# A change to a kernel

A Trainium2 kernel in raw Bass. Each change is traced through the code before it is run; then its result is given, and at the end why.

## The inputs

From the reference program:

~~~python
D_MODEL = 1024
BATCH = 1
SEQ = 256
DEPTH = 2
N_MIXERS = 2
Q_BLOCK = 128
ROPE_THETA = 10000.0
NORM_EPS = 1e-6
DIFF_HEAD_DIM = 64
DIFF_HEADS = D_MODEL // (2 * DIFF_HEAD_DIM)
DIFF_QK_WIDTH = DIFF_HEADS * 2 * DIFF_HEAD_DIM
DIFF_V_DIM = 2 * DIFF_HEAD_DIM
DIFF_V_WIDTH = DIFF_HEADS * DIFF_V_DIM
MLA_NOPE = 128
MLA_ROPE = 64
MLA_QK_DIM = MLA_NOPE + MLA_ROPE
MLA_V = 128
MLA_HEADS = D_MODEL // MLA_V
MLA_Q_LORA = 3 * D_MODEL // 8
MLA_KV_LORA = D_MODEL // 4
MLA_A_WIDTH = MLA_Q_LORA + MLA_KV_LORA + MLA_ROPE
N_GROUPS = 8
EXPERTS_PER_GROUP = 8
N_EXPERTS = N_GROUPS * EXPERTS_PER_GROUP
TOP_K = 2
EXPERT_FF = D_MODEL // 4
DEPTH_2 = 1
HEAD_DIM = 64
N_HEADS_SWA = D_MODEL // (2 * HEAD_DIM)
N_KV_SWA = max(1, N_HEADS_SWA // 4)
N_HEADS_FOX = D_MODEL // (2 * HEAD_DIM)
WINDOW = 128
BLOCK = 128
D_FF = ((8 * D_MODEL // 3 + 127) // 128) * 128
CONV_WIDTH = 3
EPS = 1e-6
NEG = -1e30
Q_A = N_HEADS_SWA * HEAD_DIM
KV_A = N_KV_SWA * HEAD_DIM
F_B = N_HEADS_FOX
def setup_inputs(seed=0):
    out = dict(first_inputs(seed))
    for name, value in second_inputs(seed + 1).items():
        if name != "x":
            out[name + "_2"] = value
    return out
def setup_inputs(seed=0):
    import zlib
    import numpy as np
    out = dict(_drawn_inputs(seed))
    spreads = {}
    factors = {'diff_lambda_k2': 4.106,
     'mla_q_a_norm': 5.603,
     'mla_kv_a_norm': 2.992,
     'mla_q_norm': 7.694,
     'mla_k_norm': 5.313,
     'moe_b_group': 3.882,
     'moe_b_expert': 3.93,
     'b_ada_2': 3.371,
     'g_attn_2': 7.717,
     'b_f_2': 3.42,
     'sinks_2': 170.309,
     'g_mlp_2': 4.803,
     'conv_b_2': 8.0}
    for name, (base, spread) in spreads.items():
        noise = np.random.default_rng([zlib.crc32(name.encode()), seed]).standard_normal(out[name].shape)
        drawn = base * np.exp(spread * noise) if base else spread * noise
        out[name] = __import__('jax').numpy.asarray(drawn.astype(out[name].dtype))
    for name, factor in factors.items():
        out[name] = (out[name] * factor).astype(out[name].dtype)
    return out
~~~

## The kernel

This version passes the check below. Parts that the changes do not touch are left out, as marked.

~~~python
import math
from contextlib import ExitStack
import numpy as np
import concourse.bass as bass
from concourse import mybir
ALU = mybir.AluOpType
ACT = mybir.ActivationFunctionType
F32 = mybir.dt.float32
I32 = mybir.dt.int32
AX = mybir.AxisListType.X
P = 128
S = 256
TT = S // P
D = 1024
# ... lines 15 to 18 left out
NB = 512
RING = 12
UNIT = 2048
# ... lines 22 to 28 left out
EXTRA = IN_BC + IN_A
KEPT_SLOTS = 16
SPARE = 2
AT_ONCE = RING + EXTRA + 1 + SPARE
# ... lines 33 to 37 left out
HEADS = 8
ROT = 64
# ... lines 40 to 45 left out
class Kind:
    def __init__(self, experts, cap):
        self.experts, self.cap, self.step = experts, cap, experts * (cap + 1)
PAIR, QUAD = Kind(2, CAP), Kind(4, NARROW)
PAIR_COL = 2 * QUAD.step
QUAD_COL = PAIR_COL + 2 * PAIR.step
def expert_tables():
    j, e, p = np.arange(P), np.arange(E), np.arange(P)
    rows = [j // k.cap * (k.cap + 1) + j % k.cap for k in (PAIR, QUAD)]
# ... lines 55 to 76 left out
    before = (np.arange(P)[:, None] < np.arange(P)[None, :]).astype(np.float32)
# ... lines 78 to 82 left out
def build(nc, t, out):
    with ExitStack() as ctx:
        def sb(name, shape, dt=F32):
            return ctx.enter_context(nc.sbuf_tensor(name, shape, dt))
        class Signal:
            def __init__(self, handle, base=0):
                self.sem, self.base = handle, base
# ... lines 90 to 94 left out
        def shared(kind, total):
            if kind not in counted_up:
                counted_up[kind] = [ctx.enter_context(nc.semaphore(kind)), 0]
            signal = Signal(*counted_up[kind])
            counted_up[kind][1] += total
            return signal
        X = sb("X", [P, TT, D])
        hn = sb("hn", [P, TT, D])
        hT = sb("hT", [P, DC, S])
        ring = sb("ring", [P, RING, UNIT])
        A = sb("A", [P, 8192])
        BC = sb("BC", [P, 10240])
# ... lines 107 to 115 left out
        ident, ones, before = at["ident"], at["ones"], at["before"]
# ... lines 117 to 144 left out
        half = stat[:, 368:384]
        bank = [ctx.enter_context(nc.psum_tensor(f"bank{i}", [P, NB], F32)) for i in range(8)]
# ... lines 147 to 150 left out
        unit_done = sem("unit_done")
        dve_step, pool_step = sem("dve_step"), sem("pool_step")
        class Steps:
            def __init__(self, signal):
                self.count_sem, self.n, self.eng = signal, 0, None
# ... lines 156 to 160 left out
        units = []
        cursor, filled, held = [0], [0] * AT_ONCE, [None] * AT_ONCE
        multiplied = []
        def take(s, view=None, src=None, spread=None):
# ... lines 165 to 169 left out
        def plan(view, src, spread=None):
            cursor[0] += 1
            return take((cursor[0] - 1) % RING, view, src, spread)
        def done_with(u):
            return unit_done(multiplied[u])
# ... lines 175 to 183 left out
        def slot(u):
            s = units[u][2]
            if s < RING:
                return ring[:, s, :]
            s -= RING
            if s > EXTRA:
                return spare_slots[:, s - EXTRA - 1, :]
            if s == EXTRA:
                return X[:, :, :].rearrange("p t d -> p (t d)")
            return BC[:, s * UNIT:(s + 1) * UNIT] if s < IN_BC else A[:, (s - IN_BC) * UNIT:(s - IN_BC + 1) * UNIT]
        def load_unit(sp, u):
            view, src, s, nth, earlier = units[u]
# ... lines 196 to 198 left out
        def unit_here(pe, u):
            pe.wait_ge(*unit_full[units[u][2]](16 * units[u][3]))
        class Stage:
            tensor = vector = scalar = gpsimd = sync = staticmethod(lambda eng: None)
        def norm_stage(tile_ready, gain, shift=None, extra=(), late_root=False, half_rows=None):
# ... lines 204 to 208 left out
            turned, out_v, out_a = shared("norm_turned", 2 * TT), shared("norm_out_v", 4 * TT), shared("norm_out_a", 4 * TT)
# ... lines 210 to 235 left out
            def turn(pe, tt):
                if late_root:
                    tile_ready(pe, tt)
                else:
                    pe.wait_ge(*scaled(tt + 1))
                rows = X if late_root else hn
                for c in range(DC):
                    i = nc.tensor.transpose(bank[4 + 2 * tt + c // 4][:, (c % 4) * P:(c % 4 + 1) * P],
                                            rows[:, tt, c:D:DC], ident)
                    if c % 4 == 3:
                        i.then_inc(turned.sem, 1)
            def evac(eng, tt, scalar):
# ... lines 248 to 272 left out
        def close_tensor(pe, products, norm):
            products.product(pe, 0)
            norm.turn(pe, 0)
            products.product(pe, 1)
        def close_vector(dve, products, norm, first_added=True):
            if not first_added:
                products.add(dve, 0, 0)
            products.add(dve, 0, 1)
            norm.scale(dve, 0)
            products.add(dve, 1, 0)
            norm.evac(dve, 0, 0)
            products.add(dve, 1, 1)
            norm.scale(dve, 1)
            norm.evac(dve, 1, 0)
# ... lines 287 to 290 left out
        def close_vector_late(dve, products, norm):
            products.add(dve, 0, 1)
            products.add(dve, 1, 0)
            norm.evac(dve, 0, 0)
            products.add(dve, 1, 1)
            norm.evac(dve, 1, 0)
# ... lines 297 to 316 left out
        def close_tensor_short(pe, products, norm, warm=0):
# ... lines 318 to 327 left out
        class OutStage:
            def __init__(self, blocks, add_to, heads_norm=None, gain=None, by_channel=False):
                self.blocks, self.add_to, self.heads_norm, self.gain = blocks, add_to, heads_norm, gain
                self.by_channel, turns = by_channel, 0 if by_channel else TT
                self.summed, self.added = shared("block_summed", 2), shared("block_added", 2 * TT)
                self.turned = shared("turn_done", 2 * turns)
                self.out_v, self.out_a = shared("turn_out_v", turns), shared("turn_out_a", turns)
            def channel(self, tt, c):
                return hn[:, tt, c * P:(c + 1) * P] if self.by_channel else hT[:, c, tt * P:(tt + 1) * P]
            def turn_bank(self, tt, g):
                return bank[((2, 3), (5, 7))[tt][g]]
            def turn_heads(self, pe, tt, g, heads_ready):
                heads_ready(pe, tt, g)
                for k in range(4):
                    c = 4 * g + k
                    i = nc.tensor.transpose(self.turn_bank(tt, g)[:, k * P:(k + 1) * P], hn[:, tt, c * P:(c + 1) * P], ident)
                i.then_inc(self.turned.sem, 1)
            def evac_heads(self, eng, tt, g):
                eng.wait_ge(*self.turned(2 * tt + g + 1))
# ... lines 347 to 356 left out
                i.then_inc((self.out_v if g else self.out_a).sem, 1)
            def heads_in(self, pe, tt, c):
                if self.by_channel:
                    self.heads_ready(pe, tt, c)
                    return
                pe.wait_ge(*(self.out_v if c >= 4 else self.out_a)(tt + 1))
            def pieces(self, pe, first, last):
                for k in range(first, last):
# ... lines 365 to 368 left out
                    u, view = self.blocks[n][1][g][0:2]
# ... lines 370 to 372 left out
                    if c == DC - 1:
                        i.then_inc(self.summed.sem, 1)
            def product(self, pe, n):
                for u, view, cn, _ in self.blocks[n][1]:
# ... lines 377 to 382 left out
                    i.then_inc(unit_done.sem, 1)
            def add(self, dve, tt, n):
                if tt == 0:
                    dve.wait_ge(*self.summed(n + 1))
                else:
                    dve.wait_ge(*done_with(self.blocks[n][1][-1][0]))
                self.add_to(tt, n, bank[2 * (1 - tt) + n][:, :]).then_inc(self.added.sem, 1)
            def ready(self, eng, tt):
                eng.wait_ge(*self.added(2 * (tt + 1)))
            def tensor(self, pe, i, heads_ready):
                if self.by_channel:
                    self.heads_ready = heads_ready
                    counts = (0, 0, 0, 0, 0, 1, 2, 2, 2, 1, 2, 1, 2, 1, 1, 1)
                    self.pieces(pe, sum(counts[:i]), sum(counts[:i + 1]))
                    return
                if self.heads_norm:
# ... lines 399 to 402 left out
                    counts = (2, 2, 0, 2, 2, 2, 1, 1)
                else:
# ... lines 405 to 407 left out
                    counts = (0, 2, 2, 2, 2, 2, 2, 2)
# ... lines 409 to 413 left out
            def tensor_end(self, pe, heads_ready):
                if self.by_channel:
                    return
                self.pieces(pe, self.left, 2 * DC)
                self.turn_heads(pe, 1, 1, heads_ready)
            def scalar(self, act, i):
                if self.by_channel:
                    return
                if i == (HEADS - 1 if self.heads_norm else HEADS):
                    self.evac_heads(act, 0, 0)
                if i == 2 * HEADS - 1:
                    self.evac_heads(act, 1, 0)
            def vector(self, dve, i):
                if self.heads_norm:
                    if i in (HEADS - 2, 2 * HEADS - 2):
                        self.heads_norm(dve, i // HEADS, 0)
                    if i == HEADS + 1:
                        self.heads_norm(dve, 0, 1)
                if i == (HEADS + 2 if self.heads_norm else HEADS) and not self.by_channel:
                    self.evac_heads(dve, 0, 1)
                if i == 2 * HEADS - 1:
                    self.add(dve, 0, 0)
            def vector_end(self, dve):
                if self.heads_norm:
# ... lines 438 to 443 stand in the diff
            copied = shared("product_copied", TT * len(blocks))
            def ps(n, tt):
                return bank[sbanks[2 * (n % 2) + tt]]
            def last_unit(n):
                return blocks[n][1][-1][0]
            def tensor(pe):
                for n, (w, parts) in enumerate(blocks):
# ... lines 451 to 454 left out
                    total = sum(p[2] for p in parts)
                    for tiles in ([(0,), (1,)] if n == 0 else [(0, 1)]):
                        if n == 0 and not column:
                            ready(pe, tiles[0])
                        seen = 0
                        for u, view, cn, keep in parts:
# ... lines 461 to 478 left out
                            if tiles[-1] == 1:
                                i.then_inc((unit_done if not keep else kept[0]).sem, 1)
# ... lines 481 to 487 left out
            def block_ready(eng, n):
                if n in kept_of:
                    eng.wait_ge(*kept[0](kept_of[n]))
                else:
                    eng.wait_ge(*done_with(last_unit(n)))
            def drain(eng):
                for n, (w, parts) in enumerate(blocks):
                    block_ready(eng, n)
                    for tt in range(TT):
                        evac(eng, n, tt, ps(n, tt)[:, 0:w]).then_inc(copied.sem, 1)
# ... lines 498 to 501 left out
        def square_units(w, ncols, order="(p c)", kc=DC, per=4, col0=0, nb=NB):
            src = w.rearrange("(p c) n -> p c n", c=kc) if order == "(p c)" else w.rearrange("(c p) n -> p c n", p=P)
            blocks = []
            for n0 in range(0, ncols, nb):
                wd = min(nb, ncols - n0)
                parts = []
                for c0 in range(0, kc, per):
                    cn = min(per, kc - c0)
                    def view(a, wd=wd, cn=cn):
                        return a[:, 0:cn * wd].rearrange("p (c n) -> p c n", c=cn)
                    u = plan(view, src[:, c0:c0 + cn, col0 + n0:col0 + n0 + wd])
                    parts.append((u, view, cn, False))
                blocks.append((wd, parts))
            return blocks
        def turn_stage(name, ready, jobs, by=None, fill_ready=None, banks=(4, 5), signal="turn_done"):
# ... lines 517 to 519 left out
            turned, out_v, out_a = (shared(signal, len(fills)), shared("turn_out_v", by_scalar.count(False)),
                                    shared("turn_out_a", by_scalar.count(True)))
            def left(eng, f):
                (eng.wait_ge(*(out_a if by_scalar[f] else out_v)(by_scalar[0:f + 1].count(by_scalar[f]))))
            def tensor(pe, first=0, last=len(fills)):
                if first == 0:
                    ready(pe)
                for f in range(first, last):
# ... lines 528 to 535 left out
                    i.then_inc(turned.sem, 1)
            def evac(eng, scalar, first, last):
                for f, fill in enumerate(fills):
                    if by_scalar[f] != scalar or not first <= f < last:
                        continue
                    eng.wait_ge(*turned(f + 1))
# ... lines 542 to 551 left out
                    i.then_inc((out_a if scalar else out_v).sem, 1)
            def vector(dve, first=0, last=len(fills)):
                evac(dve, False, first, last)
            def scalar(act, first=0, last=len(fills)):
                evac(act, True, first, last)
            def done(eng):
                eng.wait_ge(*out_v(by_scalar.count(False)))
                eng.wait_ge(*out_a(by_scalar.count(True)))
# ... lines 560 to 562 left out
        def attention_stage(name, ready, heads, scale, bias, out, filler=None, mix=False, sink=0, squares=None,
                            turned_in=pT, heads_ready=None, beside=None, scores_first=False,
# ... lines 565 to 569 left out
            by_channel = out.by_channel
            scored, masked, maxed = (shared("head_scored", maps * items), shared("head_masked", maps * items),
                                     shared("head_maxed", TT * sink))
            exped, mixed, turned = (shared("head_exped", items), shared("head_mixed", items if mix or by_channel else 0),
                                    shared("head_turned", items))
            copied, summed, stored = (shared("head_copied", items), shared("head_summed", items),
# ... lines 576 to 581 left out
            turn_bank, out_bank = bank[4], bank[6]
            def scores(i, m):
                return bank[(0, 1, 5)[i % 3] if maps == 1 else ((0, 1), (5, 7))[i % 2][m]]
            def tensor(pe):
# ... lines 586 to 600 left out
                def turn(i):
                    tt, h, w = place(i)
                    pe.wait_ge(*(mixed if mix or by_channel else exped)(i + 1))
                    if i >= 1:
                        pe.wait_ge(*copied(i))
                    for m in range(outs):
                        for j in range(tt + 1):
                            x = nc.tensor.transpose(turn_bank[:, m * w + j * P:m * w + (j + 1) * P],
                                                    SC[:, i % 3, m, j * P:(j + 1) * P], ident)
                    x.then_inc(turned.sem, 1)
# ... lines 611 to 776 left out
        def start_sync(sp):
# ... lines 778 to 783 left out
            view, src = units[0][0:2]
# ... lines 785 to 814 left out
        first = sem("first")
# ... lines 816 to 890 left out
        def rope_vector(dve):
            for n in range(4):
                for tt in range(TT):
# ... lines 894 to 900 left out
                    t2 = rot1[:, 1, :].rearrange("p (g d) -> p g d", d=ROT)
# ... lines 902 to 909 left out
        def rope_gpsimd(pool):
            for j in range(8):
# ... lines 912 to 914 left out
                nc.gpsimd.tensor_tensor(stat[:, b:b + 8], stat[:, 96:104], half[:, 0:8], ALU.pow).then_inc(p1_rs.sem, 1)
# ... lines 916 to 923 left out
        class Conditioning:
            def __init__(self, g, at_bank, spread=DC):
                self.g, self.bank, self.units, self.spread = g, bank[at_bank], [], spread
                self.copied, self.stored = shared("mod_copied", 1), shared("mod_stored", 16)
                self.formed, self.n = shared("sum_formed", spread), 0
            def plan(self, n):
                w = t["w_ada_2"].rearrange("(p c) n -> p c n", c=DC)
                for c in range(len(self.units), len(self.units) + n):
                    self.units.append(plan(lambda a: a, w[:, c, self.g * UNIT:(self.g + 1) * UNIT],
                                           self.formed(c + 2) if c < self.spread - 1 else None))
            def vector(self, dve, n):
                for c in range(self.n, self.n + n):
                    u = self.units[c]
                    unit_here(dve, u)
                    if c == 0:
                        i = nc.vector.tensor_scalar(slot(u), slot(u), cond_c[:, 0:1], None, ALU.mult)
                    else:
                        dve.wait_ge(*self.formed(c))
                        i = nc.vector.scalar_tensor_tensor(out=slot(u), in0=slot(u), scalar=cond_c[:, c:c + 1],
                                                           in1=slot(self.units[c - 1]), op0=ALU.mult, op1=ALU.add)
                    i.then_inc(self.formed.sem, 1)
                self.n += n
            def tensor(self, pe, first, last):
                for c in range(first, last):
                    u = self.units[c]
                    if c == self.spread - 1:
                        pe.wait_ge(*self.formed(self.spread))
                        rows = ones[:, 0:32]
                    else:
                        unit_here(pe, u)
                        rows = cond_c[:, c:c + 1].broadcast_to([P, 32])
# ... lines 955 to 957 left out
                    i.then_inc(unit_done.sem, 1)
            def scalar(self, act):
                act.wait_ge(*done_with(self.units[-1]))
                if self.g > 0:
                    act.wait_ge(*self.stored(0))
                nc.scalar.activation(modrow[:, :], self.bank[:, :], ACT.Copy).then_inc(self.copied.sem, 1)
                act.wait_ge(*self.copied(1))
                act.dma_start(mod_dram[self.g * UNIT:(self.g + 1) * UNIT].rearrange("(q n) -> q n", q=4),
                              modrow[0:P:32, :]).then_inc(self.stored.sem, 16)
            def bank_read(self, eng):
                eng.wait_ge(*self.copied(1))
            def ready(self, eng):
                eng.wait_ge(*self.stored(16))
        cond1, cond2, cond3 = Conditioning(0, 3), Conditioning(1, 3, 5), Conditioning(2, 3)
        cond1.plan(DC)
        class LastValues:
            def __init__(self):
                src = w_in.rearrange("(p c) n -> p c n", c=DC)
                self.units = [take(RING + EXTRA + 1 + g, self.view, src[:, 4 * g:4 * g + 4, 3072 - NB:3072]) for g in range(2)]
                self.first, self.copied = shared("head_summed", 1), shared("product_copied", TT)
            def view(self, a):
                return a.rearrange("p (c n) -> p c n", c=4)
# ... lines 980 to 983 left out
            def first_tile(self, pe):
# ... lines 985 to 989 left out
                i.then_inc(self.first.sem, 1)
            def second_tile(self, pe, i):
                for c in ((0, 1) if i == 0 else (i + 1,)):
                    x = self.product(1, c)
                    if c % 4 == 3:
                        x.then_inc(unit_done.sem, 1)
            def copy(self, act, tt):
                if tt == 0:
                    act.wait_ge(*self.first(1))
                else:
                    act.wait_ge(*done_with(self.units[1]))
# ... lines 1001 to 1026 left out
        def sub_norm(dve, tt, g):
            first = HEADS * tt + 4 * g
            dve.wait_ge(*n_rs(first + 4))
            o = hn[:, tt, 4 * g * P:(4 * g + 4) * P].rearrange("p (h d) -> p h d", d=P)
            nc.vector.tensor_tensor(o, o, stat[:, 80 + first:84 + first].unsqueeze(2).broadcast_to([P, 4, P]),
                                    ALU.mult).then_inc(n_out.sem, 1)
        def sub_gpsimd(pool):
            for i in range(TT * HEADS):
# ... lines 1035 to 1037 left out
                nc.gpsimd.tensor_tensor(stat[:, 80 + i:81 + i], ss, half[:, 0:1], ALU.pow).then_inc(n_rs.sem, 1)
        def add_x(tt, n, ps):
            xs = X[:, tt, n * NB:(n + 1) * NB]
            return nc.vector.tensor_tensor(xs, xs, ps, ALU.add)
        def hT_lhs(c, tt):
            return hT[:, c, tt * P:(tt + 1) * P]
        o1 = OutStage(square_units(t["diff_w_out"][0], D, order="(c p)"), add_x, sub_norm, subln)
        a1 = attention_stage("a1", a1_ready, [diff_head(h) for h in range(HEADS)], ROT ** -0.5, causal_bias, o1,
# ... lines 1046 to 1052 stand in the diff
            gain = gains[:, 1, layer, :]
            table_in, logits, gexp, gexp_in = (shared("table_in", 48), shared("logits", 1), shared("gexp", 2),
                                               shared("gexp_in", 1))
            router_in = shared("picked", 2)
            picked, rows_spread = shared("picked", 1), shared("picked", 1)
            counted, ranked = shared("counted", 2), shared("ranked", 1)
# ... lines 1059 to 1069 left out
            summed, added = shared("moe_summed", 3), shared("moe_added", 4)
# ... lines 1071 to 1146 left out
            def tensor(pe):
# ... lines 1148 to 1235 left out
                def block(b, m, kind, following, i=None):
                    n, u0 = kind.experts, base + m
                    def here(u):
                        s, nth = units[u][2:4]
# ... lines 1240 to 1295 left out
                with pe.If(over > 0):
# ... lines 1297 to 1299 left out
                    with pe.Fori(0, E) as e:
                        with pe.Fori(0, WINDOWS) as k:
# ... lines 1302 to 1321 left out
                            for tt in range(TT):
                                for nb in range(2):
                                    nc.tensor.matmul(bank[2 * tt + nb][:, :], f_share_at[:, tt * P:(tt + 1) * P],
                                                     f_rows_at[:, nb * NB:(nb + 1) * NB], start=False, stop=False,
                                                     skip_group_check=True)
# ... lines 1327 to 1339 left out
            def vector(dve):
# ... lines 1341 to 1371 left out
                def columns():
# ... lines 1373 to 1394 left out
                def tokens(b, nth=2):
                    dve.wait_ge(*gathered(2 * b + nth))
                    nc.vector.tensor_tensor(xg[:, 0:4, :], TOKENS[0][:, :].rearrange("p (c n) -> p c n", c=4),
                                            gain[:, 0:4].unsqueeze(2).broadcast_to([P, 4, P]), ALU.mult).then_inc(tokens_v.sem, 1)
# ... lines 1399 to 1506 left out
                with dve.If(over > 0):
# ... lines 1508 to 1527 left out
                    with dve.Fori(0, E) as e:
                        with dve.Fori(0, WINDOWS) as k:
# ... lines 1530 to 1538 left out
                            nc.vector.tensor_tensor(xg[:, :, 0:CAP], SIDE[0][:, :].rearrange("p (c n) -> p c n", c=DC),
                                                    gain.unsqueeze(2).broadcast_to([P, DC, CAP]), ALU.mult).then_inc(f_x.sem, 1)
# ... lines 1541 to 1546 left out
                            nc.vector.tensor_copy(f_rows_at[:, NB:D], SIDE[1][0:CAP, :]).then_inc(f_rows.sem, 1)
            def scalar(act):
# ... lines 1549 to 1555 left out
                nc.scalar.activation(stat[:, 9:10], half[:, 0:1], ACT.Copy).then_inc(f_down.sem, 1)
                def tokens(b, nth=1):
                    act.wait_ge(*gathered(2 * b + nth))
                    for c in range(4, DC):
                        i = nc.scalar.activation(xg[:, c, :], TOKENS[1][:, (c - 4) * P:(c - 3) * P], ACT.Identity,
                                                 scale=gain[:, c:c + 1])
                    i.then_inc(tokens_a.sem, 1)
# ... lines 1563 to 1565 left out
                def block(b, m, kind, following, i=None):
# ... lines 1567 to 1573 left out
                    nc.scalar.activation(yrow[:, NB:D], SIDE[1][:, :], ACT.Copy).then_inc(rows_a.sem, 1)
# ... lines 1575 to 1587 left out
            def sync(sp):
                def load(m, w, expert, i=None):
                    u = base + m
                    s, earlier = units[u][2], units[u][4]
                    if earlier is not None and i is None:
                        sp.wait_ge(*earlier)
                    elif earlier is not None:
                        sp.wait_ge(earlier[0], i * (12 * PER) + earlier[1])
                    expert_src = w[bass.ds(expert, 1), :, :].rearrange("e (p c) n -> p (e c n)", p=P)
                    sp.dma_start(slot(u), expert_src).then_inc(unit_full[s].sem, 16)
# ... lines 1598 to 1608 left out
                def last_halves(m, place):
                    n = QUAD.experts
                    numbers = [sp.value_load(order_i[0:1, place + q:place + q + 1], min_val=0, max_val=E - 1) for q in range(n)]
                    load_block(m, QUAD, numbers, (1,))
                    for half in range(2):
                        for q in range(n):
                            s, earlier = units[base + m + 2 * n + q][2], units[base + m + 2 * n + q][4]
                            if half == 0:
                                sp.wait_ge(*earlier)
                            src = down_w[bass.ds(numbers[q], 1), :, :].rearrange("e (p c) n -> p (e c) n", p=P)
                            dst = slot(base + m + 2 * n + q).rearrange("p (c n) -> p c n", c=2)
                            sp.dma_start(dst[:, :, half * NB:(half + 1) * NB], src[:, :, half * NB:(half + 1) * NB]
                                         ).then_inc((unit_full[s] if half else first_halves).sem, 16)
                def load_fixed(m):
                    expert, part = m // 12 * PER + m % PER, m % 12 // PER
                    load(m, (gate_w, up_w, down_w)[part], expert)
                if spare_first:
                    for m in range(KEPT_SLOTS, KEPT_SLOTS + SPARE):
# ... lines 1627 to 1633 stand in the diff
                    free(sp)
                    load_fixed(m)
                for m in ring_first:
                    load_fixed(m)
                if not spare_first:
                    for m in range(KEPT_SLOTS, KEPT_SLOTS + SPARE):
                        load_fixed(m)
                for m, free in at_once[1]:
                    free(sp)
                    load_fixed(m)
                x_free(sp)
# ... lines 1645 to 1650 stand in the diff
                load_fixed(AT_ONCE - 1)
                sp.wait_ge(*ordered(1))
                first_numbers = numbers_of(PAIR, 0)
                for m in range(AT_ONCE, 2 * 3 * PER):
                    load_fixed(m)
# ... lines 1656 to 1658 left out
                with sp.Fori(0, LOOPED) as i:
# ... lines 1660 to 1686 left out
            def tile_done(eng, tt):
                eng.wait_ge(*added(tt + 3))
            st.tensor, st.vector, st.scalar, st.gpsimd, st.sync = tensor, vector, scalar, gpsimd, sync
            def half_rows(eng, tt, nb):
                if nb == 0:
                    eng.wait_ge(*added(tt + 1))
                    return X[:, tt, 0:NB]
                eng.wait_ge(*summed(tt + 2))
# ... lines 1695 to 1723 left out
        def latent_gpsimd(pool):
            pool.wait_ge(*pe_zeroed(1))
            for k, (a, b) in enumerate(a_parts):
# ... lines 1727 to 1729 left out
                nc.gpsimd.tensor_tensor(r, r, half[:, 0:TT], ALU.pow).then_inc(a_rs.sem, 1)
# ... lines 1731 to 1789 left out
        def heads_gpsimd(pool):
            for j in range(len(l_items)):
# ... lines 1792 to 1794 left out
                nc.gpsimd.tensor_tensor(l_stat(j, 84), mean, half[:, 0:TT * L_HEADS], ALU.pow).then_inc(l_rs.sem, 1)
# ... lines 1796 to 1865 left out
        def rotary_zero_gpsimd(pool):
            m1.ready(pool, 1)
            pool.wait_ge(*n2.rooted(TT))
            nc.gpsimd.memset(BC[ROT:P, 16 * S:32 * S], 0.0).then_inc(pe_zeroed.sem, 1)
        def latents_ready(pe):
            pe.wait_ge(*pe_zeroed(1))
        def latent_head(h):
            pairs = [(lambda tt, x=x: x[:, h, 0, tt * P:(tt + 1) * P], lambda k0, k1, x=x: x[:, h, 1, k0:k1])
# ... lines 1874 to 1880 stand in the diff
        def rows_turned(eng):
            t4.ready(eng)
# ... lines 1883 to 1889 stand in the diff
        MOD = (0, 1, 3, 4)
        def load_columns(pool, k):
            m = MOD[k]
            pool.dma_start(modc[:, k, :], mod_dram[m * D:(m + 1) * D].rearrange("(p c) -> p c", c=DC)
                           ).then_inc(mod_in.sem, 16)
            pool.dma_start(b_cols[:, k, :], t["b_ada_2"][m * D:(m + 1) * D].rearrange("(p c) -> p c", c=DC)
                           ).then_inc(mod_in.sem, 16)
        def conditioning_gpsimd(pool):
            cond1.ready(pool)
            cond2.ready(pool)
# ... lines 1900 to 1904 left out
        def conditioning_vector(dve):
            dve.wait_ge(*mod_in(16 * 6))
            dv.done(nc.vector.tensor_tensor(modc[:, 0:3, :], modc[:, 0:3, :], b_cols[:, 0:3, :], ALU.add))
            scale_column(0).then_inc(mod_ready.sem, 1)
            dve.wait_ge(*mod_ready(1))
# ... lines 1910 to 1938 left out
        class SplitValues:
            def __init__(self):
                self.unit = z_unit(VB)
                self.first, self.copied = shared("head_summed", 1), shared("product_copied", TT)
# ... lines 1943 to 1947 left out
            def first_tile(self, pe):
# ... lines 1949 to 1952 left out
                i.then_inc(self.first.sem, 1)
            def second_tile(self, pe, k):
                for c in (2 * k, 2 * k + 1):
                    i = self.product(1, c)
                if c == DC - 1:
                    i.then_inc(unit_done.sem, 1)
            def copy(self, act, tt):
                if tt == 0:
                    act.wait_ge(*self.first(1))
                else:
                    act.wait_ge(*done_with(self.unit))
# ... lines 1964 to 1970 left out
        def channel_block(pe, f, b):
# ... lines 1972 to 1977 left out
            if f == 0 or b == 1:
                i.then_inc(unit_done.sem, 1)
# ... lines 1980 to 1992 left out
            def tensor(self, pe, i):
                if i < 4:
                    f = 5 + i // 2
                    if i % 2 == 0:
                        z_left(pe, f - 4 if f == 5 else 4)
                    if i == 0:
                        cond3.bank_read(pe)
                    channel_block(pe, f, i % 2)
                elif i < HEADS:
                    split_values.second_tile(pe, i - 4)
                elif i == HEADS:
                    pe.wait_ge(*split_values.copied(TT))
            def scalar(self, act, i):
                if i == 0:
                    channels_evac(act, 5)
                if i == HEADS - 2:
                    split_values.copy(act, 1)
            def vector(self, dve, i):
                if i == 2:
                    channels_evac(dve, 6)
# ... lines 2013 to 2017 left out
        forget_keys = ForgetKeys()
# ... lines 2019 to 2048 left out
        def forget_vector(dve):
# ... lines 2050 to 2059 left out
            nc.vector.tensor_tensor(f_log, f_low, f_abs, ALU.subtract).then_inc(fx_ready.sem, 1)
# ... lines 2061 to 2098 left out
        def head_pair(h):
# ... lines 2100 to 2103 left out
            def values(kt, m):
                at_col = VA + ROT * k0 if h < SWA_PAIRS else VB + P * (h - SWA_PAIRS) + ROT * m
                return z[:, kt, at_col:at_col + ROT]
            return [part(0), part(1)], values
        bias_ready = sem("bias_ready")
        pT3 = BC[:, 14 * S:20 * S]
# ... lines 2110 to 2134 left out
        gate_rows = [BC[:, 6144:6144 + D], A[:, 5632:5632 + D]]
        gate_bias = [BC[:, 7168:7168 + D], BC[:, 6144:6144 + D]]
        scratch = [(pT[:, 0:NB], A[:, 7568:7568 + NB]), (BC[:, 7168:7168 + NB], BC[:, 7680:7680 + NB])]
        g_fin = A[:, 0:D]
        fin_in = sem("fin_in")
        def gate_gpsimd(pool, k):
            m = (2, 5)[k]
            pool.dma_start(gate_rows[k], mod_dram[m * D:(m + 1) * D].partition_broadcast(P)).then_inc(gate_in[k].sem, 16)
            pool.dma_start(gate_bias[k], t["b_ada_2"][m * D:(m + 1) * D].partition_broadcast(P)).then_inc(gate_in[k].sem, 16)
# ... lines 2144 to 2146 left out
        def gated(k):
            def add(tt, n, ps):
                xs = X[:, tt, n * NB:(n + 1) * NB]
                product = scratch[k][n]
                dv.done(nc.vector.tensor_tensor(product, ps, gate_rows[k][:, n * NB:(n + 1) * NB], ALU.mult))
                return nc.vector.tensor_tensor(xs, xs, product, ALU.add)
# ... lines 2153 to 2159 stand in the diff
        up_src = t["w_up_2"].rearrange("(p c) n -> p c n", c=DC)
        down_src = t["w_down_2"].rearrange("(c p) n -> p c n", p=P)
        up_units = [[plan(lambda a: a.rearrange("p (c n) -> p c n", c=DC), up_src[:, :, c0 + j * 256:c0 + (j + 1) * 256])
                     for c0 in (DFF, 0)] for j in range(PAIRS)]
        down_units = [plan(lambda a: a.rearrange("p (c n) -> p c n", c=2), down_src[:, 2 * j:2 * j + 2, :])
# ... lines 2165 to 2177 left out
        token_sums = [hn[:, k // 2, k % 2 * NB:(k % 2 + 1) * NB].rearrange("p (c s) -> p c s", c=4) for k in range(4)]
# ... lines 2179 to 2199 left out
        def form_sums(dve, j):
# ... lines 2201 to 2206 left out
            b11, b12, b21, b22 = (weight_part(j, c, n) for c in range(2) for n in range(2))
# ... lines 2208 to 2215 left out
            nc.vector.tensor_tensor(t4s, t2s, b21, ALU.subtract).then_inc(down_formed.sem, 1)
# ... lines 2217 to 2255 left out
        def thirds_gpsimd(pool):
            pool.wait_ge(*cw_turned3(1))
            for j in range(1, PAIRS):
                if j >= 3:
                    pool.wait_ge(*done_with(up_units[j - 2][1]))
# ... lines 2261 to 2265 left out
        def mlp_tensor(pe):
# ... lines 2267 to 2327 left out
            def multiply(out, j, rows, columns):
                return nc.tensor.matmul(out[:, :], rows, columns, start=(j == 0), stop=(j == PAIRS - 1))
# ... lines 2330 to 2368 left out
        def mlp_vector(dve):
# ... lines 2370 to 2386 left out
            def rows(j, b, tt):
# ... lines 2388 to 2494 left out
        def last_gpsimd(pool):
# ... lines 2496 to 2498 left out
            nc.gpsimd.tensor_tensor(r, r, half[:, 0:1], ALU.pow).then_inc(last_rs.sem, 1)
# ... lines 2500 to 2502 left out
            nc.gpsimd.tensor_tensor(r, r, half[:, 0:1], ALU.pow).then_inc(last_rs.sem, 1)
        def last_scale(dve, k):
# ... lines 2505 to 2511 left out
            nc.vector.tensor_tensor(hn[:, 0, :], X[:, 0, :], g_fin, ALU.mult).then_inc(gained.sem, 1)
# ... lines 2513 to 2520 left out
        def _(sp):
# ... lines 2522 to 2530 left out
            for k, (tt, a, b) in enumerate(((1, 0, D), (0, 0, NB), (0, NB, D))):
                sp.wait_ge(*result(k + 1))
                sp.dma_start(out[0, tt * P:(tt + 1) * P, a:b], hn[:, tt, a:b]).then_inc(final_out.sem, 16)
            sp.wait_ge(*final_out(16 * 3))
# ... lines 2535 to 2593 left out
        def _(dve):
            dv.eng = dve
            nc.vector.memset(pT[:, 0:NB], 0.0).then_inc(cleared.sem, 1)
            for tt in range(TT):
                n1.evac(dve, tt, 0)
# ... lines 2599 to 2602 left out
            close_vector_late(dve, o1, m1.norm)
            m1.vector(dve)
            close_vector_halves(dve, m1, n2)
            fold_rope(1)
            cond2.vector(dve, 2)
            t3.vector(dve, 0, 2)
            cond2.vector(dve, 1)
            t3.vector(dve, 2)
# ... lines 2611 to 2617 stand in the diff
            gate_vector(dve, 0)
            a3.vector(dve)
            last_column_vector(dve)
            close_vector(dve, o3, n4)
            mlp_vector(dve)
        @block.tensor
        def _(pe):
# ... lines 2625 to 2629 left out
            n1.turn(pe, 0)
# ... lines 2631 to 2635 left out
            close_tensor(pe, o1, m1.norm)
            m1.tensor(pe)
            close_tensor_short(pe, m1, n2)
            pa.tensor(pe)
            pq.tensor(pe)
# ... lines 2641 to 2647 stand in the diff
            channels_tensor(pe)
            z_left(pe, 1)
            cond3.tensor(pe, DC - 1, DC)
            a3.tensor(pe)
            close_tensor(pe, o3, n4)
            mlp_tensor(pe)
INPUTS = ["x", "attn_norm", "ffn_norm", "diff_w_in", "diff_q_norm", "diff_k_norm", "diff_lambda_q1",
          "diff_lambda_k1", "diff_lambda_q2", "diff_lambda_k2", "diff_subln", "diff_w_out", "mla_w_a",
          "mla_q_a_norm", "mla_kv_a_norm", "mla_w_qb", "mla_w_kvb", "mla_q_norm", "mla_k_norm", "mla_w_out",
# ... lines 2657 to 2675 left out
~~~

## The check

Each version is built for the chip and then run in the instruction-level simulator with its race detector on. The run must end, and the outputs must be finite and agree with the reference within bounds. A version can fail by a data race, a semaphore race, a deadlock, NaN or inf, wrong values, a read of memory that it has not written, or a refusal by the build. The simulator fills memory that was never written with NaN and refuses most reads of bytes that still belong to an earlier tile.

## Change 1, to the kernel above

~~~diff
--- before.py
+++ after.py
@@ -438,6 +438,134 @@
                     self.heads_norm(dve, 1, 1)
                 if not self.by_channel:
                     self.evac_heads(dve, 1, 1)
+        class FastOutStage(OutStage):
+            T1, T3, T2, S3, T4_FIRST, S1, S2, S4, T4 = 2, 4, 6, 7, 8, 9, 10, 11, 12
+            TILE_READY = (8, 9)
+            def __init__(self, w, add_to, spare_unit):
+                src = w.rearrange("(c p) n -> p c n", p=P)
+                self.units = {}
+                for g, n in ((0, 1), (0, 0), (1, 1), (1, 0)):
+                    self.units[g, n] = plan(self.view, src[:, 4 * g:4 * g + 4, n * NB:(n + 1) * NB])
+                self.add_to, self.heads_norm, self.gain, self.by_channel = add_to, None, None, False
+                self.summed, self.added, self.formed = (shared("block_summed", 3), shared("block_added", 9),
+                                                        shared("sum_out", 12))
+                self.turned = shared("turn_done", 2 * TT)
+                self.out_v, self.out_a = shared("turn_out_v", TT), shared("turn_out_a", TT)
+                self.first_sum = self.view(spare_unit)
+            def view(self, a):
+                return a.rearrange("p (c n) -> p c n", c=4)
+            def weights(self, g, n):
+                return self.view(slot(self.units[g, n]))
+            def tokens(self, tt, g):
+                return hT[:, 4 * g:4 * g + 4, tt * P:(tt + 1) * P]
+            def token_sum(self, k):
+                return hn[:, k // 2, k % 2 * NB:(k % 2 + 1) * NB].rearrange("p (c s) -> p c s", c=4)
+            def turn_bank(self, tt, g):
+                return bank[((2, 3), (7, 5))[tt][g]]
+            def multiply(self, b, rows, columns, first=0, last=4, onto=False):
+                for c in range(first, last):
+                    i = nc.tensor.matmul(bank[b][:, :], rows[:, c, :], columns[:, c, :], start=(c == 0 and not onto),
+                                         stop=(c == 3), skip_group_check=onto)
+                return i
+            def early(self, pe, first, last):
+                for k in range(first, last):
+                    g = k // 4
+                    self.heads_in(pe, 0, 4 * g)
+                    unit_here(pe, self.units[g, 0])
+                    i = self.multiply(2 + g, self.tokens(0, g), self.weights(g, 0), k % 4, k % 4 + 1)
+                    if k % 4 == 3:
+                        i.then_inc(self.summed.sem, 1)
+            def tensor(self, pe, i, heads_ready):
+                if i == HEADS:
+                    self.turn_heads(pe, 0, 0, heads_ready)
+                    self.turn_heads(pe, 0, 1, heads_ready)
+                counts = (0, 2, 1, 1, 1, 1, 1, 1)
+                if i >= HEADS:
+                    self.early(pe, sum(counts[:i - HEADS]), sum(counts[:i - HEADS + 1]))
+                if i == HEADS + 5:
+                    self.turn_heads(pe, 1, 0, heads_ready)
+            def tensor_end(self, pe, heads_ready):
+                pe.wait_ge(*self.formed(self.S3))
+                self.multiply(0, self.token_sum(0), self.weights(0, 1), 0, 2)
+                self.turn_heads(pe, 1, 1, heads_ready)
+                self.multiply(0, self.token_sum(0), self.weights(0, 1), 2, 4).then_inc(unit_done.sem, 1)
+            def close_tensor(self, pe, norm):
+                pe.wait_ge(*self.formed(self.S1))
+                self.multiply(1, self.token_sum(1), self.first_sum).then_inc(self.summed.sem, 1)
+                pe.wait_ge(*self.formed(self.T4))
+                pe.wait_ge(*self.added(1))
+                self.multiply(2, self.token_sum(2), self.weights(0, 0), onto=True).then_inc(unit_done.sem, 1)
+                pe.wait_ge(*self.added(4))
+                self.multiply(1, self.token_sum(3), self.weights(1, 1), onto=True).then_inc(unit_done.sem, 1)
+                self.multiply(0, self.tokens(1, 1), self.weights(1, 0), 0, 2, onto=True)
+                norm.turn(pe, 0)
+                self.multiply(0, self.tokens(1, 1), self.weights(1, 0), 2, 4, onto=True).then_inc(unit_done.sem, 1)
+            def form(self, dve, nth, out, a, b, op):
+                dve.wait_ge(*self.formed(nth - 1))
+                nc.vector.tensor_tensor(out, a, b, op).then_inc(self.formed.sem, 1)
+            def form_half(self, dve, nth, out, a, b, half):
+                c = slice(2 * half, 2 * half + 2)
+                self.form(dve, nth, out[:, c, :], a[:, c, :], b[:, c, :], ALU.subtract)
+            def scalar(self, act, i):
+                if i == HEADS:
+                    self.evac_heads(act, 0, 0)
+                if i == HEADS + 5:
+                    self.evac_heads(act, 1, 0)
+            def add_next(self, dve, nth, tt, n, b):
+                if nth > 1:
+                    dve.wait_ge(*self.added(nth - 1))
+                self.add_to(tt, n, bank[b][:, :]).then_inc(self.added.sem, 1)
+            def vector(self, dve, i):
+                if i < HEADS:
+                    return
+                b11, b12, b22 = self.weights(0, 0), self.weights(0, 1), self.weights(1, 1)
+                if i == HEADS:
+                    self.evac_heads(dve, 0, 1)
+                    for u in self.units.values():
+                        unit_here(dve, u)
+                half = i % 2
+                if i < HEADS + 2:
+                    self.form_half(dve, 1 + half, self.first_sum, b12, b11, half)
+                elif i < HEADS + 4:
+                    self.form_half(dve, self.T1 + 1 + half, b12, b22, b12, half)
+                elif i < HEADS + 6:
+                    dve.wait_ge(*self.summed(1))
+                    self.form_half(dve, self.T3 + 1 + half, b11, b22, self.first_sum, half)
+                elif i == HEADS + 6:
+                    self.add_next(dve, 1, 0, 0, 2)
+                else:
+                    dve.wait_ge(*self.out_a(2))
+                    self.form(dve, self.S3, self.token_sum(0), self.tokens(0, 0), self.tokens(1, 0), ALU.subtract)
+            def vector_end(self, dve):
+                b21, t2 = self.weights(1, 0), self.weights(0, 0)
+                dve.wait_ge(*self.summed(2))
+                self.form_half(dve, self.T4_FIRST, b21, b21, t2, 0)
+                self.evac_heads(dve, 1, 1)
+                dve.wait_ge(*self.out_v(2))
+                self.form(dve, self.S1, self.token_sum(1), self.tokens(1, 0), self.tokens(1, 1), ALU.add)
+                self.form(dve, self.S2, self.token_sum(2), self.token_sum(1), self.tokens(0, 0), ALU.subtract)
+                self.form(dve, self.S4, self.token_sum(3), self.tokens(0, 1), self.token_sum(2), ALU.subtract)
+                self.form_half(dve, self.T4, b21, b21, t2, 1)
+                self.add_next(dve, 2, 0, 0, 3)
+                dve.wait_ge(*done_with(self.units[0, 1]))
+                self.add_next(dve, 3, 1, 1, 0)
+            def close_vector(self, dve, norm):
+                dve.wait_ge(*self.summed(3))
+                self.add_next(dve, 4, 1, 1, 1)
+                dve.wait_ge(*done_with(self.units[0, 0]))
+                self.add_next(dve, 5, 0, 1, 2)
+                self.add_next(dve, 6, 1, 0, 2)
+                self.add_next(dve, 7, 1, 1, 2)
+                dve.wait_ge(*done_with(self.units[1, 1]))
+                self.add_next(dve, 8, 0, 1, 1)
+                norm.evac(dve, 0, 0)
+                dve.wait_ge(*done_with(self.units[1, 0]))
+                self.add_next(dve, 9, 1, 0, 0)
+                norm.evac(dve, 1, 0)
+            def ready(self, eng, tt):
+                eng.wait_ge(*self.added(self.TILE_READY[tt]))
+            def first_sum_free(self, eng):
+                eng.wait_ge(*self.summed(3))
         def project_stage(name, ready, lhs, blocks, evac, fold=None, sbanks=(0, 1, 2, 3), turn_next=None, parted=None,
                           column=None, second=None, amid=None):
             st = Stage()
@@ -1046,7 +1174,7 @@
                              filler=cond1, mix=True, squares=sub_squares, scores_first=True, head_turned=a1_head_turned,
                              heads_ready=lambda eng, tt, g: eng.wait_ge(*n_out(2 * tt + g + 1)))
         def moe(layer, name, x_ready, x_free, rows_free, slots_free, early, after_norm=None,
-                last_vector=None, spare_first=True):
+                last_vector=None, spare_first=True, late_slot=None):
             st = Stage()
             nrm = norm_stage(x_ready, gains[:, 1, layer, :], late_root=True)
             st.norm = nrm
@@ -1627,7 +1755,8 @@
                         load_fixed(m)
                 rows_free(sp)
                 load_fixed(AT_ONCE - 5)
-                load_fixed(AT_ONCE - 4)
+                if not late_slot:
+                    load_fixed(AT_ONCE - 4)
                 ring_first = list(range(4, 4 + early))
                 at_once = [slots_free[0:2], slots_free[2:]]
                 for m, free in at_once[0]:
@@ -1645,6 +1774,9 @@
                 load_fixed(AT_ONCE - 3)
                 for m in range(4 + early, KEPT_SLOTS):
                     load_fixed(m)
+                    if late_slot and m == KEPT_SLOTS - 3:
+                        late_slot(sp)
+                        load_fixed(AT_ONCE - 4)
                 sp.wait_ge(*x_kept(1))
                 load_fixed(AT_ONCE - 2)
                 sp.wait_ge(*hn_ready(TT))
@@ -1874,7 +2006,7 @@
                      for x in (nopeT, peT)]
             return [pairs], lambda kt, m: v_l[:, kt, h, :]
         cond2.plan(5)
-        o2 = OutStage(square_units(t["mla_w_out"][0], D, order="(c p)"), add_x)
+        o2 = FastOutStage(t["mla_w_out"][0], add_x, A[:, UNIT:2 * UNIT])
         a2 = attention_stage("a2", latents_ready, [latent_head(h) for h in range(HEADS)], MLA_QK ** -0.5, causal_bias, o2,
                              head_turned=latent_head_turned, last_turned=last_keys_turned)
         m2_base = len(units)
@@ -1883,7 +2015,7 @@
         first_half_2, second_half_2 = scored_by(a2, 1, HEADS + 3), scored_by(a2, 1, 2 * HEADS - 1)
         m2 = moe(1, "m2", o2.ready, a2.ready, rows_turned,
                  [(0, first_half_2), (2, first_half_2), (1, second_half_2), (3, second_half_2)], 8, lambda pool: conditioning_gpsimd(pool),
-                 lambda dve: conditioning_vector(dve))
+                 lambda dve: conditioning_vector(dve), late_slot=o2.first_sum_free)
         m2_units = (m2_base, m2_base + 3 * E)
         mod_in, mod_ready = sem("mod_in"), sem("mod_ready")
         b_cols = stat[:, 256:288].rearrange("p (k c) -> p k c", k=4)
@@ -2153,7 +2285,7 @@
             return add
         o3 = OutStage(square_units(t["w_out_2"], D, order="(c p)"), gated(0), by_channel=True)
         a3 = attention_stage("a3", z_ready, [head_pair(h) for h in range(HEADS)], ROT ** -0.5, bias3, o3, sink=SWA_PAIRS,
-                             turned_in=pT3, beside=forget_keys)
+                             turned_in=pT3, beside=forget_keys, scores_first=True)
         n4 = norm_stage(o3.ready, modc[:, 3, :], shift=modc[:, 2, :], extra=[(mod_ready, 2)])
         FB_ = DFF // P
         PAIRS = FB_ // 2
@@ -2611,7 +2743,7 @@
             heads_vector(dve)
             t4.vector(dve, 0, K6)
             a2.vector(dve)
-            close_vector_late(dve, o2, m2.norm)
+            o2.close_vector(dve, m2.norm)
             m2.vector(dve)
             close_vector_ahead(dve, m2, n3)
             forget_vector(dve)
@@ -2641,7 +2773,7 @@
             pkv.tensor(pe)
             latents_tensor(pe)
             a2.tensor(pe)
-            close_tensor(pe, o2, m2.norm)
+            o2.close_tensor(pe, m2.norm)
             m2.tensor(pe)
             close_tensor_short(pe, m2, n3, 2)
             pz.tensor(pe)
~~~

### Trace

1. Hunks in order.
   - `FastOutStage`: four weight units, banks 0, 1, 2, 3, 5, 7, sums in `hn`, one weight sum in `A[:, UNIT:2*UNIT]`; semaphores block_summed (3), block_added (9), sum_out (12), turn_done, turn_out_v/a.
   - `moe` gains `late_slot`, and the load of `AT_ONCE - 4` moves behind m = 13.
   - `o2` becomes the new class; `m2` gets `o2.first_sum_free`.
   - `a3` gets `scores_first=True`.
   - `o2.close_vector` and `o2.close_tensor` replace the common helpers.

2. Algebra. Let A11 = tokens(0,0), A12 = tokens(0,1), A21 = tokens(1,0), A22 = tokens(1,1). DVE forms T1 = b12-b11 in `first_sum`, T3 = b22-b12 over b12, T2 = b22-T1 over b11, and b21-T2 over b21. It also forms S3 = A11-A21, S1 = A21+A22, S2 = S1-A11, S4 = A12-S2.
   - Bank 2 holds A11·b11, then adds S2·T2. Bank 3 holds A12·b21. Bank 0 holds S3·T3, then adds A22(b21-T2). Bank 1 holds S1·T1, then adds S4·b22.
   - Adds 1 and 2 give C11. Adds 5 and 8 give P1+P6+P5+P3 = C12. Adds 6 and 9 give P1+P6+P7-P4 = C21. Adds 3, 4 and 7 give P7+P5+(P1+P6) = C22. Every quadrant is right.

3. Counts. `formed`: T1 makes 1-2, T3 makes 3-4, T2 makes 5-6, S3 is 7, T4_FIRST 8, S1 9, S2 10, S4 11, T4 12; this equals the 12 reserved. `summed`: k = 3, k = 7 and the S1 product make 3. `added`: nine. Four head turns match `2 * TT`. Tile 0 is complete at add 8 and tile 1 at add 9, as `TILE_READY = (8, 9)` says.

4. Is `done_with` met by the right product? Units are planned (0,1), (0,0), (1,1), (1,0). PE increments `unit_done` after S3·T3 (unit 0,1), S2·T2 (0,0), S4·b22 (1,1) and the last half of A22·b21 (1,0). The orders agree. The lines filling `multiplied` are left out; the replaced stage also planned four units of 4 × 512 = 2048 columns, so the ring positions do not shift.

5. Early products by hand. `counts = (0, 2, 1, 1, 1, 1, 1, 1)`: i=9 does k=0,1; i=10 k=2; i=11 k=3, giving summed 1; i=12 k=4; i=15 k=7, giving summed 2. DVE overwrites b11 at i=12 only after `dve.wait_ge(*self.summed(1))`, and b21 in `vector_end` after `summed(2)`. b12 has no PE reader before `formed(self.S3)`. No weight is overwritten under a reader.

6. Banks. Item scores use `(0, 1, 5)[i % 3]`: item 13 bank 1, 14 bank 5, 15 bank 0. Can `tensor_end` write bank 0 while item 15 is still being read? The following `turn_heads(pe, 1, 1, heads_ready)` needs item 15's output, so PE has issued `turn(15)` earlier, and that waits `exped` 16. Scores have then been consumed. Head turn (1,0) goes to bank 7 at i=13 because bank 5 is still cycling; (1,1) takes bank 5 after item 14. Early products in banks 2 and 3 wait `heads_in`, hence the evacuations of those banks.

7. PSUM accumulation. `onto` gives start False on every piece. The Trainium skill's PSUM page says that a matmul without the first flag adds where the written bit is set, and that a first flag clears a whole bank by quadrant. Banks 0, 1 and 2 were wholly written by P7, P5 and P1, and nothing else starts in them meanwhile: the transposes between go to 4, 5 and 7. Bits stay set.

8. Engine against engine in one bank. PE adds to bank 2 after `added(1)`, to bank 1 after `added(4)`, and to bank 0 after that same wait, which covers add 3 since `add_next` chains. DVE reads bank 2 after unit (0,0), bank 1 after (1,1), bank 0 after (1,0). No collision.

9. `hn` reuse. token_sum(0) covers tile 0 heads 0-3; `out_a(2)` implies turned 3, so those transposes are over. token_sum(1) follows turned 2; sums 2 and 3 follow `evac_heads(dve, 1, 1)`, hence turned 4. PE reads all four before unit (1,1) is done, and add 8 follows that, so the next norm cannot reach `hn` or tile 0 of `hT` early. tokens(1,1) is tile 1, still intact during `norm.turn(pe, 0)`.

10. Waits in a circle? ACT evacuates (1,0) at i=13, PE turns it at i=13 needing items 8-11, a looser distance than items 4-7 at i=8. DVE at i=12 needs PE i=11; DVE at i=15 needs ACT i=13. In the close, `norm.evac(dve, 0, 0)` needs PE's turn, which needs add 8, already issued. No cycle.

11. The borrowed weight sum. Does `AT_ONCE - 4` name `A[:, UNIT:2*UNIT]`? The slot table is left out. The printed uses fit m=18 in A[0:2048] and m=19 in A[2048:4096] (nope and pe columns fill BC[0:8192]); with AT_ONCE = 23, m=19 is `AT_ONCE - 4`. The load waits `summed(3)`, after the last PE read, and DVE's read for T2 is earlier through `formed`. `late_slot` comes after m=13, whose ring predecessor is unit (0,0). That product comes after summed 3 on PE, so sync does not stall on it.

12. Are the earlier rows in that part of A finished at i=8? Sync used to wait `rows_turned` for it; DVE has no such explicit wait in `FastOutStage` itself. The t4 transposes are PE work ahead of scores that DVE consumes, but the lines placing the last turns (`last_keys_turned`) are left out. This stays open, without printed evidence of a late reader.

13. Ring reloads m=12..15 wait only for PE completion. DVE's last touch of each unit is behind a `formed` value that PE waited for, T4 = 12 covering T2's unit and b21. Ordered.

14. `scores_first` for a3. Its handling is in left-out lines. `forget_keys` makes keys f=5, 6 at i=0..3 and is evacuated at ACT i=0 and DVE i=2, so an earlier score could wait on a later product. The DVE evacuation at i=2 waits for PE's i=3 block; whether scores of item 4 ahead of it need more than item 2's mask is not printed. a1 already uses the flag, with mix and a filler. No printed line shows a cycle.

15. Weighing. Every printed write, wait and count of the new stage closes. The riskiest new access is DVE writing `first_sum` in A, closed on the far side by `first_sum_free` and only by inference on the near side; next is the a3 reordering, where a hang would be the symptom. No fault is established, so a pass is forecast.

Verdict before the run: it passes the check (chance of passing: 72 in 100).

### Result

The version passed the check. It also gave the right result on a Trainium2 chip.

## Why change 1 passed

A near version failed with a data race:

~~~text
RaceCondition: Single-core race (core 0)
WRITE(ring) without proper synchronization with prior op READ(ring) which is DVE instruction #748, but this WRITE is only synchronized with DVE instructions through #744. The current op is SDMA packets on HWDGE queue of SP (qSPDynamicHW) engines 0,1,2,3,4,5,6,7,8,9,10,11,12,13,14,15 (#287 on engine 0).
Prior Instruction I-5073 : DVE TensorTensor wait:S[sum_out]>=15 out=[dt.float32@ring_set+1024:[[24576, 128], [1, 1024]]] in=[dt.float32@ring_set+1024:[[24576, 128], [1, 1024]], dt.float32@ring_set+21504:[[24576, 128], [1, 1024]]] op=AluOpType.subtract  update:S[sum_out]++1
[cut]
~~~

From that version to this one:

~~~diff
--- before.py
+++ after.py
@@ -493,11 +493,9 @@
                 pe.wait_ge(*self.formed(self.S1))
                 self.multiply(1, self.token_sum(1), self.first_sum).then_inc(self.summed.sem, 1)
-                pe.wait_ge(*self.formed(self.S2))
+                pe.wait_ge(*self.formed(self.T4))
                 pe.wait_ge(*self.added(1))
                 self.multiply(2, self.token_sum(2), self.weights(0, 0), onto=True).then_inc(unit_done.sem, 1)
-                pe.wait_ge(*self.formed(self.S4))
                 pe.wait_ge(*self.added(4))
                 self.multiply(1, self.token_sum(3), self.weights(1, 1), onto=True).then_inc(unit_done.sem, 1)
-                pe.wait_ge(*self.formed(self.T4))
                 self.multiply(0, self.tokens(1, 1), self.weights(1, 0), 0, 2, onto=True)
                 norm.turn(pe, 0)
@@ -548,8 +546,8 @@
                 self.form(dve, self.S2, self.token_sum(2), self.token_sum(1), self.tokens(0, 0), ALU.subtract)
                 self.form(dve, self.S4, self.token_sum(3), self.tokens(0, 1), self.token_sum(2), ALU.subtract)
+                self.form_half(dve, self.T4, b21, b21, t2, 1)
                 self.add_next(dve, 2, 0, 0, 3)
                 dve.wait_ge(*done_with(self.units[0, 1]))
                 self.add_next(dve, 3, 1, 1, 0)
-                self.form_half(dve, self.T4, b21, b21, t2, 1)
             def close_vector(self, dve, norm):
                 dve.wait_ge(*self.summed(3))
~~~

The place most easily broken is the release of unit (0,0). Its ring slot holds `t2`, and DVE reads it until `self.form_half(dve, self.T4, b21, b21, t2, 1)`. PE's S2·T2 product releases the slot through `unit_done`, which by itself tracks only PE's read. `pe.wait_ge(*self.formed(self.T4))` before that product makes the release follow DVE's last read as well.

Of the `formed` counts, the near version waited there only for `formed(self.S2)`, beside `added(1)`; its wait for T4 stood two products later. That later wait covered b21, but unit (0,0) had already been released.

The message fits. DVE #748 reads and writes ring offset 1024, the second half of slot 0 (b21), and reads 21504 = 10 · 2048 + 1024, the second half of slot 10 (t2). Its wait for 15 is T4's `nth - 1` = 11 on a base of 4. The write was ordered only through #744, likely S2. The message does not name the written slot. The near version released slot 0 (b21) only after PE's wait for T4, so the write that was ordered too early is the one to slot 10.

The deciding rule comes from the code and the message: a reload must be ordered after every engine's last read, and a PE increment carries DVE's reads only if PE had waited for them, directly or through another engine that had. T4's second half now stands before `add_next(dve, 2, 0, 0, 3)`, so PE's earlier wait does not depend on the later adds.

The trace in hindsight. The forecast was right. Step 13 decided it: "T4 = 12 covering T2's unit and b21" is exactly the order that the near version lacked for T2's unit.

Steps 11, 12 and 14 rested on left-out lines. Step 11 inferred the slot table, step 12 left open the earlier rows in A, and step 14 left open the reordered scores. The simulator pass answers 12 and 14 for this build: no race and no hang was reported. Step 13 also took the ring predecessors of m = 12..15 from lines not fully printed; slots 0 and 10 in the near version's message agree with that placing. Step 15 ranked the write to `first_sum` as the riskiest access, whereas the near version broke at the release of unit (0,0).

To carry over. When a stage computes in place on ring weights that two engines read, check for each unit that the PE product which releases it first waits for DVE's last read of that unit, including reads made to form another unit.
